# A change to a kernel

A Trainium2 kernel in raw Bass. Each change is traced through the code before it is run; then its result is given, and at the end why.

## The inputs

From the reference program:

~~~python
D_MODEL = 1024
BATCH = 1
SEQ = 2048
DEPTH = 1
DEC_BATCH = 1
DEC_SEQ = 32
PAST_LEN = 1024
CHUNK = 64
MIX_WIDTH = D_MODEL
SB_WIDTH = MIX_WIDTH // 2
SB_HEAD_DIM = 64
SB_HEADS = SB_WIDTH // SB_HEAD_DIM
POOL_WIDTH = MIX_WIDTH - SB_WIDTH
POOL_WINDOWS = (2, 4, 8, 16)
POOL_GROUPS = len(POOL_WINDOWS)
POOL_GC = POOL_WIDTH // POOL_GROUPS
POOL_HIST = max(POOL_WINDOWS) - 1
IN_WIDTH = 3 * SB_WIDTH + POOL_WIDTH
D_FF = -(-8 * D_MODEL // (3 * 256)) * 256
Q_BLOCK = 128
ALPHA = (2 * DEPTH) ** 0.25
BETA = (8 * DEPTH) ** -0.25
LN_EPS = 1e-5
kernel_name = "stickbreak_pool_hybrid_stream_step"
_drawn_inputs = setup_inputs
def setup_inputs(seed: int = 0) -> dict:
    key = jax.random.key(seed)
    ks = jax.random.split(key, 16)
    f32 = jnp.float32
    nrm = lambda k_, s: jax.random.normal(k_, s, f32)
    col_scale = jnp.concatenate([jnp.ones((2 * SB_WIDTH,), f32), jnp.full((SB_WIDTH,), BETA, f32),
                                 jnp.ones((POOL_WIDTH,), f32)])
    return {
        "x_prompt": nrm(ks[0], (BATCH, SEQ, D_MODEL)),
        "x_sample": nrm(ks[1], (DEC_BATCH, DEC_SEQ, D_MODEL)),
        "cache_k": nrm(ks[2], (DEC_BATCH, PAST_LEN, SB_HEADS, SB_HEAD_DIM)),
        "cache_v": nrm(ks[3], (DEC_BATCH, PAST_LEN, SB_HEADS, SB_HEAD_DIM)) * BETA,
        "state_pool": nrm(ks[4], (DEC_BATCH, POOL_HIST, POOL_WIDTH)),
        "w_in": nrm(ks[5], (D_MODEL, IN_WIDTH)) * (D_MODEL ** -0.5) * col_scale[None, :],
        "pool_w": nrm(ks[6], (POOL_GROUPS, POOL_GC, POOL_GC)) * (POOL_GC ** -0.5),
        "pool_scale": 1.0 + 0.02 * nrm(ks[7], (POOL_WIDTH,)),
        "w_out": nrm(ks[8], (MIX_WIDTH, D_MODEL)) * (MIX_WIDTH ** -0.5) * BETA,
        "ln1_g": 1.0 + 0.02 * nrm(ks[9], (D_MODEL,)),
        "ln1_b": 0.02 * nrm(ks[10], (D_MODEL,)),
        "w_gate": nrm(ks[11], (D_MODEL, D_FF)) * (D_MODEL ** -0.5),
        "w_up": nrm(ks[12], (D_MODEL, D_FF)) * (D_MODEL ** -0.5) * BETA,
        "w_down": nrm(ks[13], (D_FF, D_MODEL)) * (D_FF ** -0.5) * BETA,
        "ln2_g": 1.0 + 0.02 * nrm(ks[14], (D_MODEL,)),
        "ln2_b": 0.02 * nrm(ks[15], (D_MODEL,)),
    }
def setup_inputs(seed=0):
    import zlib
    import numpy as np
    out = dict(_drawn_inputs(seed))
    spreads = {}
    factors = {'cache_k': 20.968,
     'pool_scale': 22.05,
     'ln1_g': 2.813,
     'ln1_b': 2.873,
     'ln2_g': 8.238,
     'ln2_b': 8.231,
     'cache_v': 4.312}
    for name, (base, spread) in spreads.items():
        noise = np.random.default_rng([zlib.crc32(name.encode()), seed]).standard_normal(out[name].shape)
        drawn = base * np.exp(spread * noise) if base else spread * noise
        out[name] = __import__('jax').numpy.asarray(drawn.astype(out[name].dtype))
    for name, factor in factors.items():
        out[name] = (out[name] * factor).astype(out[name].dtype)
    return out
~~~

## The kernel

This version passes the check below. Parts that the changes do not touch are left out, as marked.

~~~python
import itertools
from collections import namedtuple
from contextlib import ExitStack, contextmanager
import concourse.bass as bass
from concourse import mybir
F32 = mybir.dt.float32
F32R = mybir.dt.float32r
ALU = mybir.AluOpType
ACT = mybir.ActivationFunctionType
P = 128
D = 1024
KD = D // P
SEQ = 2048
DEC = 32
# ... lines 15 to 20 left out
HD = 64
HC = SBW // P
WINDOWS = (2, 4, 8, 16)
HIST = 15
# ... lines 25 to 29 left out
BLOCKS = 4
BT = 4
BW = BT * P
# ... lines 33 to 49 left out
ITEMS = list_items()
N = len(ITEMS)
BASE = [next(n for n in range(N) if ITEMS[n].block == b) for b in range(BLOCKS)] + [N]
def r32(ap):
    return ap.bitcast(F32)
def build(nc, x_prompt, x_sample, cache_k, cache_v, state_pool, w_in, pool_w, pool_scale, w_out,
# ... lines 56 to 61 left out
    sp = state_pool.rearrange("a t c -> (a t) c")
# ... lines 63 to 79 left out
    def sem(n):
        used.append(nc.alloc_semaphore(name=n))
        return used[-1]
# ... lines 83 to 99 left out
    with top:
        passed = nc.alloc_semaphore(name="passed")
        bank = [top.enter_context(nc.psum_tensor(f"bank{i}", [P, 512], F32)) for i in range(8)]
# ... lines 103 to 108 left out
        with phase() as ctx:
            stream(nc, ctx, sem, sb, passed, bank, ident, ident_r, mask, mask_r, maskd_r, eps_t, qT_d, kT_d, kcT_d,
                   vp_d, vs_d, vc_d, mixT_d, xp, xs, ck, cv, sp, w_in, pool_w, pool_scale, w_out, ln1_g, ln1_b,
                   w_gate, w_up, w_down, ln2_g, ln2_b, yp, ys, kp_out, vp_out, ks_out, vs_out, pp_out, ps_out)
def stream(nc, ctx, sem, sb, passed, bank, ident, ident_r, mask, mask_r, maskd_r, eps_t, qT_d, kT_d, kcT_d, vp_d, vs_d, vc_d,
           mixT_d, xp, xs, ck, cv, state, w_in, pool_w, pool_scale, w_out, ln1_g, ln1_b, w_gate, w_up, w_down,
           ln2_g, ln2_b, yp, ys, kp_out, vp_out, ks_out, vs_out, pp_out, ps_out):
    XW = BW + DEC
# ... lines 117 to 123 left out
    ROOM = 67744
# ... lines 125 to 133 left out
        lo = sb(ctx, n, [P, *dims], F32R)
# ... lines 135 to 145 left out
    room_end = nc.sbuf_base
    at = [0]
    def piece(n, dims, dt=F32R, rows=P):
        size = 4
        for x in dims:
            size *= x
        size = -(-size // 32) * 32
        at[0] += size
        assert at[0] <= ROOM
        return nc.alloc_sbuf_tensor_at(n, [rows, *dims], dt, offset=room_end - ROOM + at[0] - size)
    def again(n, dims, dt, rows=P):
        size = 4
        for d in dims:
            size *= d
        return nc.alloc_sbuf_tensor_at(n, [rows, *dims], dt, offset=room_end - ROOM + at[0] - size)
    k_st = [piece(f"k_st{u}", (BW,)) for u in range(RK)]
    v_st = [piece(f"v_st{u}", (BT, P)) for u in range(RV)]
    q_st = [piece(f"q_st{u}", (2, BW)) for u in range(2)]
# ... lines 164 to 172 stand in the diff
    for u in range(2):
        hi, lo = piece(f"wo_hi{u}", (KD, QW)), piece(f"wo_lo{u}", (KD, QW))
        wo.append([hi, lo, again(f"wo_raw{u}", (KD, QW), F32)])
    low = nc.alloc_sbuf_tensor_at("low_rows", [P, D], F32, offset=room_end - ROOM)
    class Places:
        def __init__(self, start, size):
            self.at, self.end = start, start + size
        def tile(self, n, dims, dt=F32R, rows=P):
# ... lines 181 to 187 left out
    SEEN = HIST + 1
    S0 = SEEN + BW + SEEN
# ... lines 190 to 204 left out
    colu, lad, qk, col, vparts, d_parts, nat = ([x, y, y, y] for x, y in zip(
# ... lines 206 to 210 left out
    hist, rcount = first_room.tile("hist", (4, SEEN), F32), first_room.tile("rcount", (SEEN,), F32)
    pw = [weights_room.tile(f"pw{j}", (4, P)) for j in range(2)]
    pscale, halo = weights_room.tile("pscale", (4,), F32), weights_room.tile("halo", (4, SEEN), F32)
    KEY, POOLED, VALUE, QUERY = "kuvq"
    W_COLUMN = {QUERY: 0, KEY: 4, VALUE: 8, POOLED: 12}
    CHUNKS = [(kind, c) for c in range(4) for kind in (POOLED, KEY, VALUE)] + [(QUERY, c) for c in range(4)]
    PS = 64
    NP = BLOCKS * len(CHUNKS)
    def place(n):
        return (n // 16, *CHUNKS[n % 16])
    def done_slot(n):
# ... lines 222 to 227 stand in the diff
        return [(0, BW // 2), (BW // 2, BW // 2)] if m < 2 or m >= 14 else [(0, BW)]
    def work_of(b, s):
        if s < 8 or s >= PS - 8:
            e, part = (s % 8) // 2 % 2, (s % 8) // 4
            return (0 if s < 8 else 14) + e, part, range(4 * (s % 2), 4 * (s % 2) + 4)
# ... lines 233 to 250 left out
        b, kind, c = place(n)
# ... lines 252 to 267 left out
    def order_of(n, kind):
        b, k, c = place(n)
        assert k == kind
        return 4 * b + c
# ... lines 272 to 280 left out
    w_loaded = [sem(f"w_loaded{u}") for u in range(3)]
    x_in = [sem(f"x_in{t}") for t in range(BT + 1)]
    w_hi, w_lo, first_w_lo, p_done = sem("w_hi"), sem("w_lo"), sem("first_w_lo"), sem("p_done")
    p_evicted = [sem(f"p_evicted{u}") for u in range(2)]
    p_hi, p_vhi, p_vlo = sem("p_hi"), sem("p_vhi"), sem("p_vlo")
    nat_turned, nat_done = sem("nat_turned"), sem("nat_done")
# ... lines 287 to 293 stand in the diff
    kc_loaded, kc_turned, kc_hi, kc_lo, kc_stored = (sem(f"kc_{n}") for n in ("loaded", "turned", "hi", "lo", "stored"))
    vc_loaded, vc_hi, vc_lo, vc_stored = (sem(f"vc_{n}") for n in ("loaded", "hi", "lo", "stored"))
    k_loaded, v_loaded = ([sem(f"{n}_loaded{u}") for u in range(r)] for n, r in (("k", RK), ("v", RV)))
    q_loaded = [sem(f"q_loaded{u}") for u in range(2)]
    q_zeroed, z_parts, av_parts = sem("q_zeroed"), sem("z_parts"), sem("av_parts")
    z_done, beta_done, rest_done, left_done, carry_done, a_done, turn_done, aT_hi, aT_lo, av_done = (
        sem(f"a_{n}") for n in ("z", "beta", "rest", "left", "carry", "a", "turn", "aT_hi", "aT_lo", "av"))
    o_low, o_high, o_sum, o_hi_done, o_lo_done, o_stored = (
        sem(f"o_{n}") for n in ("low", "high", "sum", "hi", "lo", "stored"))
    mixT_loaded, x_loaded, par_loaded = sem("mixT_loaded"), sem("x_loaded"), sem("par_loaded")
    wo_loaded = [sem(f"wo_loaded{u}") for u in range(2)]
    wo_hi, wo_lo, m_sums, m_added = (sem(n) for n in ("wo_hi", "wo_lo", "m_sums", "m_added"))
    bn, var, lnd, rs, centred, normed, shifted = (
        sem(f"n_{n}") for n in ("bn", "var", "ln", "rs", "centred", "normed", "shifted"))
    x_turned, x_hi, x_lo = (sem(f"x_{n}") for n in ("turned", "hi", "lo"))
    g_loaded = [sem(f"g_loaded{u}") for u in range(4)]
    d_loaded = [sem(f"d_loaded{u}") for u in range(2)]
    g_hi, g_lo, u_lo, d_hi, d_lo = (sem(n) for n in ("g_hi", "g_lo", "u_lo", "d_hi", "d_lo"))
    gate_up, sig, silu, prod, h_hi, h_lo, down, summed = (
        sem(f"f_{n}") for n in ("gate_up", "sig", "silu", "prod", "h_hi", "h_lo", "down", "sum"))
    y_stored, filled = sem("y_stored"), sem("filled")
    last_up, last_prod, last_hi, last_lo = (sem(f"last_{n}") for n in ("up", "prod", "hi", "lo"))
    folded = sem("folded")
    blank, made, cast = sem("c_blank"), sem("c_made"), sem("c_cast")
    gain_moved, end_normed, end_shifted = sem("end_gain"), sem("end_normed"), sem("end_shifted")
    GU_BANK, D_BANK, Z_BANK, T_BANK, O_BANK = 0, 2, 4, 6, 7
# ... lines 320 to 323 left out
    for n, it in enumerate(ITEMS):
# ... lines 325 to 334 left out
    def add_load(loads, ring, n, head, last_user, issues):
        j = len(loads)
        old = loads[j - ring] if j >= ring else None
        part = head % 4 if ITEMS[n].sample else 3
# ... lines 339 to 342 left out
    for n, it in enumerate(ITEMS):
# ... lines 344 to 349 left out
                q_of[it.group] = add_load(q_loads, 2, n, it.head, last, 4)
    macro_of_k = {j: n for n, js in k_of.items() for j in js}
    macro_of_v = {j: n for n, js in v_of.items() for j in js}
    macro_of_q = {j: next(n for n in range(N) if ITEMS[n].group == g) for g, j in q_of.items()}
    group_last = {it.group: n for n, it in enumerate(ITEMS)}
    o_issues = [0]
    for g in sorted(group_last):
        o_issues.append(o_issues[-1] + 2)
    def columns(u):
        it = ITEMS[u]
        if it.sample:
            return slice(0, it.width)
        return slice((u - it.macro) * P if it.first else 0, BW)
    def own_heads(ap):
        return bass.AP(ap.tensor, ap.offset, [ap.ap[0], [P + DEC, 4], [1, DEC]])
    def opens_group(u):
        it = ITEMS[u]
# ... lines 367 to 374 left out
        return next(g for g, (lo, hi) in enumerate(SEGMENTS) if lo <= n < hi)
# ... lines 376 to 383 left out
    LEAD, PIECES = 13, 10
    MIX_SUM, MIX_ADD = LEAD + 3, LEAD + 4
# ... lines 386 to 405 left out
        total, before = sum(weights), 0
# ... lines 407 to 430 left out
    with nc.Block() as block:
        @block.sync
        def _(sp):
            def load_k(j):
# ... lines 435 to 442 left out
                rows = slice(ld.head * HD, ld.head * HD + HD)
# ... lines 444 to 468 left out
            def load_q(j):
# ... lines 470 to 475 left out
                for x, half in ((0, 0), (0, 1), (1, 0), (1, 1)):
# ... lines 477 to 481 left out
                    else:
                        row = ld.head * HD
                        sp.dma_start(own_heads(r32(slot[s, x, 0:DEC])), r32(qT_d[j, row:row + 4 * HD, SEQ:TOK]).rearrange("(h d) t -> d h t", h=4))\
                          .then_inc(q_loaded[ld.slot], 16)
            def store_o(g):
                it = ITEMS[group_last[g]]
                sp.wait_ge(o_lo_done, g + 1)
# ... lines 489 to 498 stand in the diff
                if ld.freed_by is not None:
                    free = ld.freed_by + lag - (ld.parts_before is not None)
# ... lines 501 to 530 left out
            def load_parameters(which, b):
# ... lines 532 to 534 left out
                for dst, src in zip((gain, bias), (ln1_g, ln1_b) if which == 1 else (ln2_g, ln2_b)):
                    sp.dma_start(dst[:], src.rearrange("(a n) -> a n", a=1).broadcast_to([P, D])).then_inc(par_loaded, 16)
            def load_piece(b, x):
                if x in (0, 5):
                    load_wo(b, x // 5)
                else:
# ... lines 541 to 544 left out
                    if tiles_of(b) > BT and q == 3:
                        to = mixT[0][:, :, BW + j * DEC:XW + j * DEC]
                        sp.dma_start(r32(to), r32(src[:, :, SEQ:TOK])).then_inc(mixT_loaded, 16)
# ... lines 548 to 554 left out
            def load_wo(b, c):
                if c >= 2:
                    sp.wait_ge(m_sums, mix_count(b) + (c - 1) * tiles_of(b))
                sp.dma_start(wo[c % 2][2][:], w_out.rearrange("(k p) n -> p k n", p=P)[:, :, c * QW:(c + 1) * QW])\
# ... lines 559 to 566 stand in the diff
                if m == 0:
                    groups = max(it.group for it in ITEMS if it.block == b) + 1
                    sp.wait_ge(o_stored, 16 * o_issues[groups])
                if m == LEAD:
                    load_parameters(1, b)
                if m < LEAD:
                    for x in range(m * PIECES // LEAD, (m + 1) * PIECES // LEAD):
                        load_piece(b, x)
                for c in (2, 3):
                    if m == MIX_SUM + (c - 1) * nt:
                        load_wo(b, c)
                if m == MIX_SUM + 4 * nt and b < BLOCKS - 1:
# ... lines 579 to 583 left out
            def load_gate(L):
# ... lines 585 to 588 left out
                elif L < 3:
                    sp.wait_ge(p_done, NP - 2 + L)
# ... lines 591 to 606 left out
            def store_y(b, t):
                sp.wait_ge(shifted, ln_tiles[ln_index(2, b)] + t + 1)
                dst = ys if t == BT else yp[b * BW + t * P:b * BW + (t + 1) * P, :]
                sp.dma_start(dst, tile(b, t)[rows_of(t), :]).then_inc(y_stored, 16)
# ... lines 611 to 633 left out
            def store_keys_or_queries(n):
                b, kind, c = place(n)
                sp.wait_ge(p_evicted[n % 2], n // 2 + 1)
                store_pair(n, kT_d if kind == KEY else qT_d, c * P)
            def store_pooled(n):
                sp.wait_ge(pooled_lo, order_of(n, POOLED) + 1)
                store_pair(n, mixT_d, SBW + place(n)[2] * P)
            def store_natural(n):
                b, kind, c = place(n)
                dst, dst_s = (kp_out, ks_out) if kind == KEY else (vp_out, vs_out)
# ... lines 644 to 648 left out
            def store_values(n):
                b, kind, c = place(n)
                sp.wait_ge(p_vlo, order_of(n, VALUE) + 1)
# ... lines 652 to 733 left out
            for b in range(BLOCKS):
# ... lines 735 to 762 left out
                if b < BLOCKS - 1:
                    for d in range(2 * BT):
                        background(next(slot))
# ... lines 766 to 768 left out
            for half in range(2):
                cols = slice(half * 512, half * 512 + 512)
                sp.wait_ge(end_shifted, half + 1)
                sp.dma_start(ys[:, cols], acc_s[SAMPLE_ROWS, cols]).then_inc(y_stored, 16)
            sp.wait_ge(y_stored, 16 * (BT * BLOCKS + 2))
            sp.wait_ge(o_stored, 16 * o_issues[-1])
        @block.tensor
        def _(pe):
            def scores(n, heads):
                it = ITEMS[n]
                z = bank[z_at[n]][:, 0:it.width]
# ... lines 780 to 816 left out
            def values(u, heads=(0,)):
# ... lines 818 to 820 left out
                if opens_group(u) and it.group and 0 in heads:
                    pe.wait_ge(o_low, it.group)
                    pe.wait_ge(o_high, it.group)
# ... lines 824 to 868 left out
            def mixing(b, m):
                j, nt = m - MIX_SUM, tiles_of(b)
# ... lines 871 to 874 left out
                if j == 0:
                    pe.wait_ge(mixT_loaded, 128 * (b + 1) + 32 * (nt > BT))
# ... lines 877 to 921 left out
            def product(b, s):
                m, part, ks = work_of(b, s)
                n = 16 * b + m
# ... lines 925 to 934 stand in the diff
                    pe.wait_ge(x_lo, x_before(b) + (2 if part == 0 else BT + (b == 0)))
                hi, lo, _ = gw[(n + 2) % 3]
                for k in ks:
                    for x, (weight, j) in enumerate(((hi, 0), (hi, 1), (lo, 0))):
                        y = pe.matmul(p_bank(b, n, slice(first, first + w)), weight[:, k, :], x1T[j][:, k, first:first + w],
                                      start=k == 0 and x == 0, stop=k == KD - 1 and x == 2)
                if part == len(parts) - 1 and ks.stop == KD:
                    y.then_inc(p_done, 1)
            def to_natural(n):
                b, kind, c = place(n)
                i = nat_use[n]
                pe.wait_ge(p_evicted[n % 2], n // 2 + 1)
# ... lines 947 to 953 left out
            def turn_tails(n):
# ... lines 955 to 961 stand in the diff
                else:
                    if c:
                        pe.wait_ge(pooled_lo, 4 * b + c)
                    pe.wait_ge(kc_lo, cached_before(b, done_slot(n) + 1 - PS * b))
                    pe.transpose(bank[D_BANK + 1][:, 0:P], colu[b][:, SEEN + BW - P:SEEN + BW], ident[:, :])\
                      .then_inc(tails_turned, 1)
            def pool_product(n):
                b, kind, c = place(n)
                i = order_of(n, POOLED)
                pe.wait_ge(d_lo_done, i + 1)
                if i:
                    pe.wait_ge(pooled_lo, i)
                if cached_before(b, done_slot(n) + 7 - PS * b):
                    pe.wait_ge(kc_lo, cached_before(b, done_slot(n) + 7 - PS * b))
# ... lines 976 to 1021 left out
            def first_gate_and_up(i):
# ... lines 1023 to 1025 left out
                if i % 2 == 0 and half == 0:
                    pe.wait_ge((g_lo, u_lo)[g], 1)
                    pe.wait_ge(p_evicted[g], NP // 2)
# ... lines 1029 to 1122 left out
        def _(act):
            def attention(g, s):
                lo, hi = SEGMENTS[g]
                u = lo + s - AT_V - 1
# ... lines 1127 to 1137 stand in the diff
                    cols = columns(u)
                    act.wait_ge(turn_done, u + 1)
                    if u >= 2:
                        act.wait_ge(av_done, u - 1)
                    act.activation(aT[u % 2][0][:, cols], bank[t_at[u]][:, cols], ACT.Copy).then_inc(aT_hi, 1)
# ... lines 1143 to 1151 left out
                    act.activation(z, z, ACT.Sigmoid, scale=-1.0).then_inc(rest_done, 1)
                u = lo + s - AT_V - 2
# ... lines 1154 to 1160 stand in the diff
                reciprocal_root(i, tiles, op)
            def reciprocal_root(i, tiles, op):
# ... lines 1163 to 1168 left out
            def norm(i, t, op):
# ... lines 1170 to 1172 left out
                act.activation(x, x, ACT.Copy, scale=rstd[:, t:t + 1]).then_inc(normed, 1)
            def mixing(b, m):
                nt = tiles_of(b)
                for c in range(4):
                    if m == (LEAD, LEAD + 1, MIX_SUM + 2 * nt - 1, MIX_SUM + 3 * nt - 1)[c]:
                        act.wait_ge(wo_loaded[c % 2], 16 * (2 * b + c // 2 + 1))
                        hi, _, raw = wo[c % 2]
                        act.activation(hi[:], raw[:], ACT.Copy).then_inc(wo_hi, 1)
# ... lines 1181 to 1196 left out
            def gate_hi(L):
                act.wait_ge(g_loaded[L % 4], 16 * (L // 4 + 1))
                act.activation(gw[L % 4][0][:], gw[L % 4][2][:], ACT.Copy).then_inc(g_hi, 1)
            def down_hi(pair, e):
                act.wait_ge(d_loaded[e], 16 * (pair + 1))
                act.activation(dw[e][0][:], dw[e][2][:], ACT.Copy).then_inc(d_hi, 1)
# ... lines 1203 to 1216 left out
            def hidden_hi(b, p, e):
# ... lines 1218 to 1220 left out
                act.activation(hT[e][0][:, 0:w], hT[e][2][:, 0:w], ACT.Copy).then_inc(h_hi, 1)
# ... lines 1222 to 1228 left out
            def weights_hi(n):
                act.wait_ge(w_loaded[(n + 2) % 3], 16 * (n // 3 + 1))
                hi, _, raw = gw[(n + 2) % 3]
                act.activation(hi[:], raw[:], ACT.Copy).then_inc(w_hi, 1)
# ... lines 1233 to 1245 left out
            def evict(n):
# ... lines 1247 to 1251 left out
                elif kind == QUERY:
                    pair_hi(n, HD ** -0.5).then_inc(p_hi, 1)
                elif kind == VALUE:
                    whole(n).then_inc(p_evicted[n % 2], 1)
                else:
# ... lines 1257 to 1264 left out
                    m.then_inc(p_evicted[n % 2], 1)
            def values_hi(n):
                b, kind, c = place(n)
                act.wait_ge(nat_turned, nat_use[n] + 1)
                if order_of(n, VALUE):
                    act.wait_ge(v_stored, v_stored_before(order_of(n, VALUE)))
# ... lines 1271 to 1311 left out
            for b in range(BLOCKS):
                for s in range(PS):
# ... lines 1314 to 1317 left out
                    if s == 0 and b == 0:
                        weights_hi(1)
                    if s == 1 and b == 0:
                        for t in (2, 3, BT):
                            turned_hi(t, px_bank(0, t), t)
                        weights_hi(2)
                    if s in (PS - 4, PS - 2):
# ... lines 1325 to 1332 stand in the diff
                        differences_hi(done_at[S - 5])
                    if (b, s - 1) in KC_AT:
                        cached_keys_hi(KC_AT.index((b, s - 1)))
                    if S - 8 in done_at and place(done_at[S - 8])[1] == POOLED:
# ... lines 1337 to 1339 left out
            evict(NP - 1)
            gate_hi(1)
            turned_hi(XP + 2, D_BANK, 2)
            for b in range(BLOCKS):
# ... lines 1344 to 1392 left out
                else:
                    for n, (first, w) in enumerate(chunks(b)):
# ... lines 1395 to 1399 left out
                        act.activation(hT[1][0][:, cols], hT[1][2][:, cols], ACT.Copy).then_inc((last_hi, h_hi)[n], 1)
# ... lines 1401 to 1403 left out
            for half in range(2):
                act.activation(bank[Z_BANK + half][:], gain[:, half * 512:half * 512 + 512], ACT.Copy).then_inc(gain_moved, 1)
# ... lines 1406 to 1411 left out
            for half in range(2):
                x = acc_s[:, half * 512:half * 512 + 512]
                act.wait_ge(centred, ln_tiles[last] + BT + 1)
                act.activation(x, x, ACT.Copy, scale=rstd[:, BT:BT + 1]).then_inc(end_normed, 1)
        @block.vector
        def _(dve):
            def attention(g, s):
                lo, hi = SEGMENTS[g]
                u = lo + s - AT_V - 1
# ... lines 1421 to 1435 stand in the diff
                    dve.wait_ge(aT_hi, u + 1)
                    dve.tensor_tensor(aT[u % 2][1][:, cols], bank[t_at[u]][:, cols], r32(aT[u % 2][0][:, cols]),
                                      ALU.subtract).then_inc(aT_lo, 1)
# ... lines 1439 to 1447 left out
                                           ALU.mult, ALU.max).then_inc(left_done, 1)
                u = lo + s - AT_V - 2
# ... lines 1450 to 1456 stand in the diff
                for half in range(2):
                    m = dve.bn_stats(stats[:, t, half, :], tile(b, t)[:, half * 512:half * 512 + 512])
                m.then_inc(bn, 1)
                dve.wait_ge(bn, x + 1)
                dve.sem_inc(passed, 1)
                dve.bn_aggr(mv[:, t, :], stats[:, t, :, :].rearrange("p a b -> p (a b)")).then_inc(var, 1)
            def centre(i, t):
# ... lines 1464 to 1467 left out
                dve.scalar_tensor_tensor(x, x, mv[:, t, 0:1], gain[:], ALU.subtract, ALU.mult).then_inc(centred, 1)
            def fold(done):
                dve.tensor_copy(low[SAMPLE_ROWS, :], acc_s[LOW_ROWS, :]).then_inc(folded, 1)
                dve.wait_ge(folded, done + 1)
            def add_fold(done):
                dve.tensor_tensor(acc_s[SAMPLE_ROWS, :], acc_s[SAMPLE_ROWS, :], low[SAMPLE_ROWS, :], ALU.add).then_inc(folded, 1)
                dve.wait_ge(folded, done + 2)
# ... lines 1475 to 1481 stand in the diff
                j = m - MIX_ADD
                if 0 <= j < 4 * nt:
                    c, t = divmod(j, nt)
                    if j == 0:
                        dve.wait_ge(x_loaded, 16 * (BT * (b + 1) + (nt > BT)))
                    dve.wait_ge(m_sums, mix_count(b) + j + 1)
                    x = tile(b, t)[:, c * QW:(c + 1) * QW]
                    dve.scalar_tensor_tensor(x, x, ALPHA, bank[Z_BANK + j % 2][:, 0:QW], ALU.mult, ALU.add)\
# ... lines 1490 to 1492 left out
                if 0 <= t < BT:
                    dve.wait_ge(m_added, mix_count(b) + 3 * nt + t + 1)
# ... lines 1495 to 1497 left out
                if nt > BT:
                    if t == BT:
                        dve.wait_ge(m_added, mix_count(b) + 4 * nt)
# ... lines 1501 to 1559 left out
            def weights_lo(n):
                dve.wait_ge(w_hi, n + 1)
                hi, lo, raw = gw[(n + 2) % 3]
                dve.tensor_tensor(lo[:], raw[:], r32(hi[:]), ALU.subtract).then_inc(first_w_lo, 1)
            def pair_lo(n):
# ... lines 1565 to 1573 left out
                m.then_inc(p_evicted[n % 2], 1)
            def values_lo(n):
                b, kind, c = place(n)
                dve.wait_ge(p_vhi, order_of(n, VALUE) + 1)
# ... lines 1578 to 1592 left out
            links = itertools.count(1)
            def link(m):
                m.then_inc(u_link, 1)
                dve.wait_ge(u_link, next(links))
# ... lines 1597 to 1615 stand in the diff
                    if b == 0:
                        few = WINDOWS[c] - 1
                        link(m)
                        link(dve.tensor_tensor(d[:, 0:few], src[:, SEEN:SEEN + few], rcount[:, 0:few], ALU.mult))
                        m = dve.tensor_tensor(d[:, 0:few], d[:, 0:few], here[:, SEEN:SEEN + few], ALU.subtract)
                    m.then_inc(d_made, 1)
            def differences_lo(n):
                b, kind, c = place(n)
                w = S0 + DEC - SEEN if b == 0 else BW
                dve.wait_ge(d_hi_done, order_of(n, POOLED) + 1)
                dve.tensor_tensor(d_parts[b][1][:], lad[b][(c + 1) % 2][:, 0:w], r32(d_parts[b][0][:]), ALU.subtract)\
                   .then_inc(d_lo_done, 1)
            def tails(b, c):
# ... lines 1629 to 1633 left out
                if b == 0:
                    dve.tensor_copy(tails_first[:], bank[O_BANK][0:DEC, 0:P]).then_inc(tails_done, 1)
                else:
                    dve.tensor_copy(gain[:, 0:P], bank[D_BANK + 1][:, 0:P]).then_inc(tails_done, 1)
            def pool_lo(n):
                b, kind, c = place(n)
                u = pair_of(n)
                dve.wait_ge(pooled_hi, order_of(n, POOLED) + 1)
# ... lines 1642 to 1648 left out
            def cached_keys_lo(t):
                dve.wait_ge(kc_hi, t + 1)
                dve.tensor_tensor(kparts[:, 1, :, :].rearrange("p c n -> p (c n)"), bank[D_BANK + 1][:],
                                  r32(kparts[:, 0, :, :].rearrange("p c n -> p (c n)")), ALU.subtract).then_inc(kc_lo, 1)
            def turned_lo(done, at, t):
                dve.wait_ge(x_hi, done + 1)
                cols = cols_of(t) if t < BT else slice(BW, XW)
                for q in range(2):
                    src = bank[at + q][:, :].rearrange("p (k n) -> p k n", k=4)
                    to = (slice(None), slice(4 * q, 4 * q + 4), cols)
# ... lines 1659 to 1666 left out
            for h in range(4):
                s = slice(DEC * h, DEC * h + DEC)
                dve.tensor_copy(maskd_r[s, 0:DEC], mask[s, s]).then_inc(cast, 1)
            dve.memset(zero_t[:], 0.0).then_inc(filled, 1)
            dve.memset(acc_s[:], 0.0).then_inc(filled, 1)
# ... lines 1672 to 1678 stand in the diff
            turned_lo(1, px_bank(0, 1), 1)
            for b in range(BLOCKS):
                for s in range(PS):
                    S = PS * b + s
                    background(next(slot))
# ... lines 1684 to 1691 left out
                    if S == 6:
                        for k in range(2):
                            dve.wait_ge(pre_loaded[1], 16)
                            if k == 0:
                                link(dve.tensor_copy(pw[0][:], pw_raw[:]))
                            else:
                                link(dve.tensor_tensor(pw[1][:], pw_raw[:], r32(pw[0][:]), ALU.subtract))
# ... lines 1699 to 1709 stand in the diff
                    if S - 2 in done_at and place(done_at[S - 2])[1] == POOLED and b in (0, BLOCKS - 1):
                        tails(b, place(done_at[S - 2])[2])
# ... lines 1712 to 1811 left out
            for half in range(2):
                x = acc_s[:, half * 512:half * 512 + 512]
                dve.wait_ge(end_normed, half + 1)
                dve.tensor_tensor(x, x, bias[:, half * 512:half * 512 + 512], ALU.add).then_inc(end_shifted, 1)
        @block.gpsimd
        def _(pool):
# ... lines 1818 to 1853 left out
            def affine(i, t):
# ... lines 1855 to 1858 left out
                if t < BT:
                    pool.tensor_tensor(x, x, bias[:], ALU.add).then_inc(shifted, 1)
                else:
                    pool.wait_ge(shifted, done)
                    pool.tensor_tensor(x[SAMPLE_ROWS, :], x[SAMPLE_ROWS, :], bias[SAMPLE_ROWS, :], ALU.add).then_inc(shifted, 1)
# ... lines 1864 to 1873 left out
            def up_lo(L):
                pool.wait_ge(g_hi, L + 1)
                pool.tensor_tensor(gw[L % 4][1][:], gw[L % 4][2][:], r32(gw[L % 4][0][:]), ALU.subtract).then_inc(u_lo, 1)
            def down_lo(pair, e):
                pool.wait_ge(d_hi, 2 * pair + e + 1)
                pool.tensor_tensor(dw[e][1][:], dw[e][2][:], r32(dw[e][0][:]), ALU.subtract).then_inc(d_lo, 1)
            def background(slot):
                for kind, b, s in due.get(slot, ()):
                    (attention, mixing)[kind](b, s)
            def weights_lo(n):
# ... lines 1884 to 1889 stand in the diff
                pool.wait_ge(kc_stored, 32 * (t + 1))
                pool.tensor_copy(vparts_c[:, :, 0, :], src).then_inc(vc_hi, 1)
                pool.wait_ge(vc_hi, t + 1)
                pool.tensor_tensor(vparts_c[:, :, 1, :], src, r32(vparts_c[:, :, 0, :]), ALU.subtract).then_inc(vc_lo, 1)
# ... lines 1894 to 1901 left out
            slot = itertools.count()
            for b in range(BLOCKS):
# ... lines 1904 to 1911 stand in the diff
            for b in range(BLOCKS):
                for p in range(PAIRS):
                    pair = PAIRS * b + p
                    for i in range(4):
                        background(next(slot))
# ... lines 1917 to 1946 left out
def kernel(**inputs):
# ... lines 1948 to 1953 left out
    for name in _INS:
        a = _np.ascontiguousarray(inputs[name])
        arrays[f"in_{name}_dram"] = a
        args.append(nc.dram_tensor(f"in_{name}_dram", a.shape, _mybir.dt.from_np(a.dtype), kind="ExternalInput").ap())
    for i, shape in enumerate(_OUTS):
        args.append(nc.dram_tensor(f"out_{i}_dram", shape, _mybir.dt.float32, kind="ExternalOutput").ap())
# ... lines 1960 to 1962 left out
~~~

## The check

Each version is built for the chip and then run in the instruction-level simulator with its race detector on. The run must end, and the outputs must be finite and agree with the reference within bounds. A version can fail by a data race, a semaphore race, a deadlock, NaN or inf, wrong values, a read of memory that it has not written, or a refusal by the build. The simulator fills memory that was never written with NaN and refuses most reads of bytes that still belong to an earlier tile.

## Change 1, to the kernel above

~~~diff
--- before.py
+++ after.py
@@ -164,9 +164,11 @@
     beta = [piece(f"beta{u}", (BW,), F32) for u in range(RB)]
     left = [piece(f"left{u}", (BW + 8,), F32) for u in range(RL)]
     aT = [[piece(f"aT{u}{j}", (BW,)) for j in range(2)] for u in range(2)]
-    o_hi, o_lo = piece("o_hi", (BW,), F32R, HD), piece("o_lo", (BW,), F32R, HD)
-    o_t = again("o_t", (BW,), F32, HD)
-    o_top = nc.alloc_sbuf_tensor_at("o_top", [HD, BW], F32, offset=room_end - ROOM + at[0] - 8 * BW)
+    o_hi, o_lo = piece("o_hi", (BW,)), piece("o_lo", (BW,))
+    o_t = again("o_t", (BW,), F32)
+    o_top = nc.alloc_sbuf_tensor_at("o_top", [P, BW], F32, offset=room_end - ROOM + at[0] - 8 * BW)
+    def rows_for(g):
+        return slice(0, HD) if g % 2 == 0 else slice(HD, P)
     at[0] = 0
     mixT = [piece(f"mixT{j}", (KD, w)) for j, w in enumerate((XW + DEC, BW))]
     wo = []
@@ -222,6 +224,11 @@
         m = n % 16
         return PS * (n // 16) + (6 + 2 * m if m < 2 else 62 + 2 * (m - 14) if m >= 14 else 4 * m + 4)
     done_at = {done_slot(n): n for n in range(NP)}
+    split_at = {done_slot(n) + (2 if n % 16 == 14 else 3): n + 3 for n in range(NP - 3)}
+    def by_vector(n):
+        return n < 3 or n % 16 == 1
+    def split_count(n):
+        return sum(by_vector(x) == by_vector(n) for x in range(n + 1))
     def parts_of(b, m):
         if b == 0:
             return [(0, BW // 2), (BW // 2, BW // 2 + DEC)]
@@ -287,7 +294,7 @@
     u_link, d_made, d_hi_done, d_lo_done = (sem(f"u_{n}") for n in ("link", "d", "d_hi", "d_lo"))
     pooled, pooled_hi, pooled_lo = sem("pooled"), sem("pooled_hi"), sem("pooled_lo")
     tails_turned, tails_done, hist_turned = sem("tails_turned"), sem("tails_done"), sem("hist_turned")
-    hist_done = sem("hist_done")
+    hist_done, ladder_link, ladder_done = sem("hist_done"), sem("ladder_link"), sem("ladder_done")
     pre_loaded, pre_done = [sem(f"pre_loaded{k}") for k in range(3)], sem("pre_done")
     parts_stored = [sem(f"parts_stored{u}") for u in range(2)]
     nat_stored, v_stored, tails_stored = sem("nat_stored"), sem("v_stored"), sem("tails_stored")
@@ -489,10 +496,10 @@
                 for j, part in enumerate((o_hi, o_lo)):
                     if it.sample:
                         dst = mixT_d[j, it.head * HD:(it.head + 4) * HD, SEQ:TOK].rearrange("(h d) t -> d h t", h=4)
-                        src = part[:, 0:4 * DEC].rearrange("d (h t) -> d h t", h=4)
+                        src = part[rows_for(g), 0:4 * DEC].rearrange("d (h t) -> d h t", h=4)
                     else:
                         dst = mixT_d[j, it.head * HD:(it.head + 1) * HD, it.block * BW:(it.block + 1) * BW]
-                        src = part[:, :]
+                        src = part[rows_for(g), :]
                     sp.dma_start(r32(dst), r32(src)).then_inc(o_stored, 16)
             def step_of(ld, lag, wanted):
                 free = 0
@@ -559,8 +566,8 @@
                   .then_inc(wo_loaded[c % 2], 16)
             def mixing(b, m):
                 nt = tiles_of(b)
-                t = m - 11
-                if 0 <= t < BT:
+                t = (m - 5) // 3 if b == 0 else m - 11
+                if 0 <= t < BT and (b or m % 3 == 2):
                     if b == 0:
                         sp.wait_ge(x_turned, x_before(3))
                     load_x(b, t)
@@ -925,10 +932,7 @@
                 parts = parts_of(b, m)
                 first, w = parts[part]
                 if part == 0 and ks.start == 0:
-                    if n < 3:
-                        pe.wait_ge(first_w_lo, n + 1)
-                    else:
-                        pe.wait_ge(w_lo, n - 2)
+                    pe.wait_ge(first_w_lo if by_vector(n) else w_lo, split_count(n))
                     if n >= 2:
                         pe.wait_ge(p_evicted[n % 2], n // 2)
                 if m < 2 and ks.start == 0 and len(parts) == 2:
@@ -955,7 +959,7 @@
                 b, kind, c = place(n)
                 pe.wait_ge(p_evicted[n % 2], n // 2 + 1)
                 if b == 0:
-                    pe.wait_ge(hist_done, 1)
+                    pe.wait_ge(hist_done, 2)
                     if c:
                         pe.wait_ge(pooled_lo, c)
                     pe.transpose(bank[O_BANK][0:DEC, 0:P], colu[0][:, S0:S0 + DEC], ident[:, :]).then_inc(tails_turned, 1)
@@ -1127,11 +1131,12 @@
                 if lo <= u < hi and closes_group(u):
                     og = ITEMS[u].group
                     act.wait_ge(av_done, u + 1)
-                    if og:
-                        act.wait_ge(o_stored, 16 * o_issues[og])
-                    to, src = o_t[:, :], bank[O_BANK][HD:P, :]
+                    rows = rows_for(og)
+                    if og > 1:
+                        act.wait_ge(o_stored, 16 * o_issues[og - 1])
+                    to, src = o_t[rows, :], bank[O_BANK][HD:P, :]
                     if ITEMS[u].sample:
-                        to, src = o_t[:, 0:P].rearrange("d (h t) -> d h t", h=4), own_heads(bank[O_BANK][HD:P, 0:DEC])
+                        to, src = o_t[rows, 0:P].rearrange("d (h t) -> d h t", h=4), own_heads(bank[O_BANK][HD:P, 0:DEC])
                     act.activation(to, src, ACT.Copy).then_inc(o_low, 1)
                 u = lo + s - AT_HI
                 if lo <= u < hi:
@@ -1154,7 +1159,7 @@
                 if lo <= u < hi and closes_group(u):
                     og, w = ITEMS[u].group, P if ITEMS[u].sample else BW
                     act.wait_ge(o_sum, og + 1)
-                    act.activation(o_hi[:, 0:w], o_t[:, 0:w], ACT.Copy).then_inc(o_hi_done, 1)
+                    act.activation(o_hi[rows_for(og), 0:w], o_t[rows_for(og), 0:w], ACT.Copy).then_inc(o_hi_done, 1)
             def deviation(i, tiles, op):
                 act.wait_ge(var, ln_tiles[i] + tiles.stop)
                 act.preload_act_table_set("natural_log_exp_and_others")
@@ -1325,8 +1330,8 @@
                         turned_hi(x_before(b + 1) + (s - PS + 4) // 2, D_BANK, (s - PS + 4) // 2)
                     if S in done_at:
                         evict(done_at[S])
-                    if S - 3 in done_at and done_at[S - 3] + 3 < NP:
-                        weights_hi(done_at[S - 3] + 3)
+                    if S in split_at:
+                        weights_hi(split_at[S])
                     if S - 4 in done_at and place(done_at[S - 4])[1] == VALUE:
                         values_hi(done_at[S - 4])
                     if S - 5 in done_at and place(done_at[S - 5])[1] == POOLED:
@@ -1421,15 +1426,16 @@
                 if lo <= u < hi and closes_group(u):
                     og, w = ITEMS[u].group, P if ITEMS[u].sample else BW
                     dve.wait_ge(av_done, u + 1)
-                    if og:
-                        dve.wait_ge(o_stored, 16 * o_issues[og])
-                    to, src = o_top[:, :], bank[O_BANK][0:HD, :]
+                    rows = rows_for(og)
+                    if og > 1:
+                        dve.wait_ge(o_stored, 16 * o_issues[og - 1])
+                    to, src = o_top[rows, :], bank[O_BANK][0:HD, :]
                     if ITEMS[u].sample:
-                        to, src = o_top[:, 0:P].rearrange("d (h t) -> d h t", h=4), own_heads(bank[O_BANK][0:HD, 0:DEC])
+                        to, src = o_top[rows, 0:P].rearrange("d (h t) -> d h t", h=4), own_heads(bank[O_BANK][0:HD, 0:DEC])
                     dve.tensor_copy(to, src).then_inc(o_high, 1)
                     dve.wait_ge(o_high, og + 1)
                     dve.wait_ge(o_low, og + 1)
-                    dve.tensor_tensor(o_t[:, 0:w], o_top[:, 0:w], o_t[:, 0:w], ALU.add).then_inc(o_sum, 1)
+                    dve.tensor_tensor(o_t[rows, 0:w], o_top[rows, 0:w], o_t[rows, 0:w], ALU.add).then_inc(o_sum, 1)
                 u = lo + s - AT_HI
                 if lo <= u < hi:
                     cols = columns(u)
@@ -1450,7 +1456,8 @@
                 if lo <= u < hi and closes_group(u):
                     og, w = ITEMS[u].group, P if ITEMS[u].sample else BW
                     dve.wait_ge(o_hi_done, og + 1)
-                    dve.tensor_tensor(o_lo[:, 0:w], o_t[:, 0:w], r32(o_hi[:, 0:w]), ALU.subtract)\
+                    rows = rows_for(og)
+                    dve.tensor_tensor(o_lo[rows, 0:w], o_t[rows, 0:w], r32(o_hi[rows, 0:w]), ALU.subtract)\
                        .then_inc(o_lo_done, 1)
             def statistics(i, t):
                 b, x = LN[i][1], ln_tiles[i] + t
@@ -1475,7 +1482,7 @@
             def mixing(b, m):
                 nt = tiles_of(b)
                 for c in range(4):
-                    if m == (LEAD, LEAD + 1, MIX_SUM + 2 * nt - 1, MIX_SUM + 3 * nt - 1)[c]:
+                    if m == (LEAD + 1, LEAD + 2, MIX_SUM + 2 * nt - 1, MIX_SUM + 3 * nt - 1)[c]:
                         dve.wait_ge(wo_hi, 4 * b + c + 1)
                         hi, lo, raw = wo[c % 2]
                         dve.tensor_tensor(lo[:], raw[:], r32(hi[:]), ALU.subtract).then_inc(wo_lo, 1)
@@ -1597,19 +1604,8 @@
             def difference_step(n, x):
                 b, kind, c = place(n)
                 here, end = colu[b], S0 + DEC if b == 0 else SEEN + BW
-                if x == 0:
-                    if b == 0:
-                        link(dve.tensor_copy(here[:, S0 - SEEN:S0], hist[:, c, :]))
-                    else:
-                        link(dve.tensor_copy(here[:, 0:SEEN], halo[:, c, :]))
-                    dve.wait_ge(p_evicted[n % 2], n // 2 + 1)
-                    if b < BLOCKS - 1:
-                        link(dve.tensor_copy(halo[:, c, :], here[:, BW:SEEN + BW]))
-                if x <= c:
-                    back, dst, src = 1 << x, lad[b][x % 2], lad[b][(x + 1) % 2] if x else here
-                    link(dve.tensor_tensor(dst[:, 2 * back - 1:end], src[:, 2 * back - 1:end],
-                                           src[:, back - 1:end - back], ALU.add))
                 if x == c + 1:
+                    dve.wait_ge(ladder_done, order_of(n, POOLED) + 1)
                     src, d = lad[b][c % 2], lad[b][(c + 1) % 2]
                     m = dve.scalar_tensor_tensor(d[:, 0:end - SEEN], src[:, SEEN:end], 1.0 / WINDOWS[c], here[:, SEEN:end],
                                                  ALU.mult, ALU.subtract)
@@ -1672,7 +1668,7 @@
             dve.wait_ge(filled, 2)
             for t in range(SEEN):
                 dve.memset(rcount[:, t:t + 1], 1.0 / (t + 1))
-            dve.memset(colu[0][:, 0:SEEN], 0.0)
+            dve.memset(colu[0][:, 0:SEEN], 0.0).then_inc(hist_done, 1)
             slot = itertools.count()
             weights_lo(0)
             turned_lo(0, px_bank(0, 0), 0)
@@ -1699,11 +1695,13 @@
                         dve.wait_ge(hist_turned, 1)
                         dve.tensor_copy(hist[:], bank[O_BANK][:, 0:4 * DEC].rearrange("p (g n) -> p g n", g=4)[:, :, 0:SEEN])\
                            .then_inc(hist_done, 1)
-                        dve.wait_ge(hist_done, 1)
+                        dve.wait_ge(hist_done, 2)
                     if s in (PS - 4, PS - 2):
                         turned_lo(x_before(b + 1) + (s - PS + 4) // 2, D_BANK, (s - PS + 4) // 2)
                     if S in done_at and place(done_at[S])[1] in (KEY, QUERY):
                         pair_lo(done_at[S])
+                    if S in split_at and by_vector(split_at[S]):
+                        weights_lo(split_at[S])
                     for x in range(5):
                         if S - x in done_at and place(done_at[S - x])[1] == POOLED:
                             difference_step(done_at[S - x], x)
@@ -1884,6 +1882,30 @@
                 pool.wait_ge(w_hi, n + 1)
                 hi, lo, raw = gw[(n + 2) % 3]
                 pool.tensor_tensor(lo[:], raw[:], r32(hi[:]), ALU.subtract).then_inc(w_lo, 1)
+            links = itertools.count(1)
+            def link(m):
+                m.then_inc(ladder_link, 1)
+                pool.wait_ge(ladder_link, next(links))
+            def ladder_step(n, x):
+                b, kind, c = place(n)
+                here, end = colu[b], S0 + DEC if b == 0 else SEEN + BW
+                if x == 0:
+                    if order_of(n, POOLED):
+                        pool.wait_ge(d_lo_done, order_of(n, POOLED))
+                    if b == 0:
+                        pool.wait_ge(hist_done, 2)
+                        link(pool.tensor_copy(here[:, S0 - SEEN:S0], hist[:, c, :]))
+                    else:
+                        link(pool.tensor_copy(here[:, 0:SEEN], halo[:, c, :]))
+                    pool.wait_ge(p_evicted[n % 2], n // 2 + 1)
+                    if b < BLOCKS - 1:
+                        link(pool.tensor_copy(halo[:, c, :], here[:, BW:SEEN + BW]))
+                if x <= c:
+                    back, dst, src = 1 << x, lad[b][x % 2], lad[b][(x + 1) % 2] if x else here
+                    link(pool.tensor_tensor(dst[:, 2 * back - 1:end], src[:, 2 * back - 1:end],
+                                            src[:, back - 1:end - back], ALU.add))
+                if x == c:
+                    pool.sem_inc(ladder_done, 1)
             def cached_values(t):
                 src = vin[:, :].rearrange("p (h d) -> p h d", h=HEADS)
                 pool.wait_ge(vc_loaded, 16 * (t + 1))
@@ -1904,8 +1926,11 @@
                 for s in range(PS):
                     S = PS * b + s
                     background(next(slot))
-                    if S - 3 in done_at and done_at[S - 3] + 3 < NP:
-                        weights_lo(done_at[S - 3] + 3)
+                    if S in split_at and not by_vector(split_at[S]):
+                        weights_lo(split_at[S])
+                    for x in range(4):
+                        if S - x in done_at and place(done_at[S - x])[1] == POOLED:
+                            ladder_step(done_at[S - x], x)
                     if (b, s - 5) in KC_AT:
                         cached_values(KC_AT.index((b, s - 5)))
             up_lo(1)
~~~

### Trace

1. Hunks in order.
   - `o_hi`, `o_lo`, `o_t`, `o_top` go from 64 to 128 rows; `rows_for(g)` picks a half by parity.
   - `split_at`, `by_vector` and `split_count` are added.
   - `ladder_link` and `ladder_done` are added.
   - `store_o` reads `rows_for(g)`.
   - SP `mixing` moves the block 0 `load_x` calls.
   - PE `product` picks `first_w_lo` or `w_lo`, with new counts.
   - `turn_tails` waits `hist_done` 2.
   - ACT output copy: half rows, and `o_stored` at `o_issues[og - 1]`. ACT `o_hi` uses half rows.
   - ACT `weights_hi` follows `split_at`.
   - DVE output copy, sum and `o_lo`: half rows, same `o_stored` change.
   - DVE `wo_lo` for c = 0, 1 comes one slot later.
   - DVE `difference_step` loses the ladder; the `colu` memset gains an increment; DVE takes some weight splits.
   - Pool gains `ladder_step` and fewer `weights_lo`.

2. Output space. `piece` and `again` compute the size from `dims` alone, without rows, so the byte offsets do not change. Size is 512*4 = 2048; `o_t` overlays `o_lo`, and `o_top` at minus 8*512 = 4096 overlays `o_hi`. Does any operand become illegal? Group 1 has `o_t[64:128]` and `o_top[64:128]`, both SBUF inputs starting in quadrant 2. For group 0 both start at 0. The PSUM source half is copied as before on ACT and DVE. No fault of placement.

3. Weight split counts. `done_slot` gives 6, 8, 12, ... 56, 60 → m=14: 62, m=15: 64, next m=0: 70, next m=1: 72. `split_at`: n=0 → slot 9 for 3; n=14 → 64 for 17; n=15 → 67 for 18; n=16 → 73 for 19. Last is n=60, block 3 m=12: slot 192+52+3 = 247 for 63. No two keys collide. Vector takes 0, 1, 2, 17, 33, 49; `split_count(17)` = 4, the fourth `first_w_lo` increment. `split_count(3)` = 1 on `w_lo`, and `split_count(18)` = 18+1-4 = 15: Pool's 3..16 (14) plus 18. ACT still produces `w_hi` in n order, so `wait_ge(w_hi, n + 1)` is right on both engines. Counts close.

4. `hist_done`. Increments are the DVE `memset` of `colu[0][:, 0:SEEN]` and the DVE copy into `hist`, total 2. Waits on PE, DVE and Pool all ask 2, which needs both. Pool reads `hist` and the memset columns only after 2. Closed.

5. Ladder on Pool. For n=0, c=0: copy `hist` into `here[:, S0-SEEN:S0]`, link; wait `p_evicted[0]` at 1; copy the halo, link; x=0 writes `lad[0]`, link; `pool.sem_inc(ladder_done, 1)`. Can the sequencer increment run early? `link` has already waited for the add's own completion semaphore, so the add is finished. DVE at x=1 waits 1 and reads `lad[0]`. For c=3, adds run at x=0..3 and the last writes `lad[1]`; DVE at x=4 reads `lad[3 % 2]` = `lad[1]`. The next chunk waits `d_lo_done` at its order, after DVE read the old `lad` and after the ACT high part. `halo` is written and read by Pool alone, in linked steps. The GPSIMD operands are all SBUF tensors.

6. Could the ladder hang? Pooled chunks in block 0 have done slots 6, 16, 28, 40; the Pool wait at 16 needs the first `d_lo_done`, whose DVE half waits only on slots near 6 to 12. The removed block's `p_evicted` wait is carried through `ladder_done`. Pool writes `colu[:, 0:SEEN]` ahead of `p_evicted`, but the tail transposes read `SEEN+BW-P` onward or `S0` onward, disjoint. The guard inside `evict` is left out. No failure is shown.

7. Moved `load_x` for block 0: m = 5, 8, 11, 14 give t = 0, 1, 2, 3, each once. For b>0, m-11 stands. The `x_turned` wait is kept. `tile` and the slot table are left out, so nothing can be held against it. The later `wo_lo` slots LEAD+1 and LEAD+2 still precede MIX_SUM = LEAD+3 for first use.

8. Output group reuse. Old code: `act.wait_ge(o_stored, 16 * o_issues[og])`, with `o_issues[g]` = 2g. For og=2 that was 64, every increment of groups 0 and 1. Each group issues two DMAs of 16 on the one semaphore, so each new group was gated on all earlier stores. New code for og=2: `16 * o_issues[1]` = 32, meant as "group 0 stored".

9. Question: can group 1's store be in flight at that wait? Group 1's copies have `og > 1` false, so they wait for no store. `store_o(1)` waits only `o_lo_done` 2, then issues two DMAs. `o_lo_done` 2 follows the compute of group 1 and says nothing of group 0's DMA. PE's group opening waits `o_low` and `o_high`, not stores. So by these waits alone DMAs of groups 0 and 1 may both be outstanding, with increments up to 64 on `o_stored`, while ACT and DVE wait for 32.

10. Does queue order save it? The Trainium skill's DMA page says completion is not FIFO per issuing engine, and that two in-flight DMAs sharing a semaphore let a wait pass on the later DMA's early increments; it asks for one semaphore per in-flight slot. By these waits alone, 24 increments from group 0 plus 8 from group 1 could make 32. ACT then writes `o_t[0:64]` and DVE writes `o_top[0:64]`, bytes that group 0's store may still be reading unless another wait has shown it complete.

11. Does it recur or get closed later? At og=3 the wait is 64, with up to 96 posted if store 2 is issued. Group 2's own `o_stored` wait asked only for the same 32, so that wait does not repair the order. The SP wait in `mixing` at m=0 asks for all groups of a block and does not stand between consecutive groups of that block. Several other rings in the printed code use one semaphore per slot (`k_loaded{u}`, `w_loaded{u}`, `parts_stored{u}`); this new two-slot ring does not.

12. Ranking: the ladder, the weight split and the history counts close on their lines. The parity ring of output rows on a single `o_stored` leaves a wait that different DMAs' increments can meet. The data overwrite is its consequence; the ambiguous wait at og=2 is met first. The forecast is a semaphore race on `o_stored`. The remaining doubt is whether lines left out order consecutive stores.

Verdict before the run: it fails with a semaphore race (chance of passing: 22 in 100).

### Result

The version failed with a semaphore race.

~~~text
SemaphoreRace: Activation (I-20117) waits for semaphore $180 o_stored >= 96, which can be met by SP (I-431) (incremented it to 80), SP (I-432) (incremented it to 96) and also by SP (I-455) (incremented it to 112), SP (I-456) (incremented it to 128): on hardware the wait may pass after either.
~~~

## Trying a fix

Step 11 has it, for later groups: `o_stored >= 96` is `16 * o_issues[3]`, so ACT stands at og=4. Instructions 431 and 432, reaching 80 and 96, are group 2's stores; 455 and 456, reaching 112 and 128, are group 3's, issued without waiting for group 2's.

~~~diff
--- before.py
+++ after.py
@@ -494,4 +494,6 @@
                 it = ITEMS[group_last[g]]
                 sp.wait_ge(o_lo_done, g + 1)
+                if g:
+                    sp.wait_ge(o_stored, 16 * o_issues[g])
                 for j, part in enumerate((o_hi, o_lo)):
                     if it.sample:
~~~

SP now issues group g's stores only after all `16 * o_issues[g]` earlier increments. Group og-1's increments therefore follow those that ACT and DVE count, and both waits become unambiguous. Totals, semaphores and the two halves stay as they are. The new SP wait depends only on DMAs already issued, so it adds no cycle. The main risk is a second fault in the moved ladder or `load_x` calls, whose guards are partly left out. Chance of passing: 80 in 100.

The patched version passed the check.

The run confirms the added wait: with `16 * o_issues[g]` on SP, no group's stores add to `o_stored` until those of all earlier groups have landed. No second fault showed; the version was not run on a chip. The patch cures the fault but orders more than needed. Stores of consecutive groups, from different row halves, no longer overlap, and SP's later loads queue behind the wait. A semaphore per parity in `store_o`, ACT and DVE would avoid both, if SP's waits on `o_stored` in `mixing` and at its end became waits on both semaphores.

## Why change 1 failed

The rule comes from the Trainium skill's DMA page: completion is not FIFO per issuing engine, and two in-flight DMAs that share a semaphore can let a wait pass early. Before the change, `16 * o_issues[og]` counted every store issued so far, and the next store came only after that wait. On a chip the changed version could therefore store overwritten bytes (not run).

The trace in hindsight. The forecast was right. Steps 8 to 10 decided it: the shared `o_stored`, the wait lowered by one group, and the DMA page's rule. One statement is not borne out and one is wrong. Step 12 says "the ambiguous wait at og=2 is met first"; the message names the wait of og = 4. Why the waits at 32 and 64 were not reported is not shown. Step 3 wrongly lists 60 among the done slots; `4 * m + 4` ends at 56 for m = 13, and the next is 62. That slip touches no later count: 4 and 15 for splits 17 and 18, and slot 247 for 63, hold. The pass of the patched version settles, for the simulator, the doubts on the ladder, the `hist_done` count, the moved `load_x` and the weight split, since the patch leaves their lines alone. Steps 6 and 7 rested partly on left-out lines, as they said.

To carry over. When a change lets a second buffer's DMA stores stay in flight by lowering a reuse wait by one group, check whether both buffers' stores increment one semaphore. If they do, and nothing orders the later store after the earlier one or after the wait, the lower count no longer says which store has finished.
